# Moving the low-part split of each step's last weight block from GpSimd to VectorE, outside the output-projection steps of the second mixer

A Trainium2 kernel in raw Bass, reviewed for correctness before it was run.

## The reference

~~~python
import math
import jax
import jax.numpy as jnp
from jax import lax
import numpy as np
D_MODEL = 1024
BATCH = 1
SEQ = 256
DEPTH = 2
N_EVEN = (DEPTH + 1) // 2
N_ODD = DEPTH // 2
D_HYENA = D_MODEL // 2
HYENA_ORDER = 2
SHORT_CONV = 3
FILTER_EMB = 33
FILTER_ORDER = 64
DECAY_FAST_PCT = 0.3
DECAY_SLOW_PCT = 1.5
DECAY_TARGET = 1e-2
HEAD_DIM = 64
N_Q_HEADS = (D_MODEL - D_HYENA) // HEAD_DIM
N_KV_HEADS = 2
WINDOW = 128
BLOCK = 128
D_IN0 = (HYENA_ORDER + 1) * D_HYENA + (N_Q_HEADS + 2 * N_KV_HEADS) * HEAD_DIM
RWKV_HEAD = 64
RWKV_HEADS = D_MODEL // RWKV_HEAD
LORA_W = 64
LORA_A = 64
LORA_G = 160
GN_EPS = 64e-5
D_FF = 2816
NORM_EPS = 1e-6
kernel_name = 'hybrid_hyena_swa_rwkv7_macaron_encoder'
def rms_norm(x, g, eps=NORM_EPS):
    xf = x.astype(jnp.float32)
    y = xf * lax.rsqrt(jnp.mean(xf * xf, axis=-1, keepdims=True) + eps)
    return (y * g.astype(jnp.float32)).astype(x.dtype)
def swiglu(x, w_gate, w_up, w_down):
    return (jax.nn.silu(x @ w_gate) * (x @ w_up)) @ w_down
def alibi_slopes(n_heads):
    return 2.0 ** (-8.0 * jnp.arange(1, n_heads + 1, dtype=jnp.float32) / n_heads)
def hyena_filter(L, f1_w, f1_b, f2_w, f2_b, f3_w, f3_b, f4_w, sin_freq):
    f32 = jnp.float32
    pos = jnp.arange(L, dtype=f32)
    t = pos / max(L - 1, 1)
    bands = (FILTER_EMB - 1) // 2
    freqs = jnp.linspace(1e-4, bands - 1, bands, dtype=f32)
    ang = (2.0 * math.pi / L) * pos[:, None] * freqs[None, :]
    z = jnp.concatenate([t[:, None], jnp.cos(ang), -jnp.sin(ang)], axis=-1)
    freq = sin_freq.astype(f32)
    hf = jnp.sin(freq * (z @ f1_w.astype(f32) + f1_b.astype(f32)))
    hf = jnp.sin(freq * (hf @ f2_w.astype(f32) + f2_b.astype(f32)))
    hf = jnp.sin(freq * (hf @ f3_w.astype(f32) + f3_b.astype(f32)))
    hf = hf @ f4_w.astype(f32)
    deltas = jnp.abs(jnp.linspace(math.log(DECAY_TARGET) / DECAY_SLOW_PCT,
                                  math.log(DECAY_TARGET) / DECAY_FAST_PCT, D_HYENA, dtype=f32))
    window = jnp.exp(-t[:, None] * deltas[None, :])
    h_f = hf[:, :D_HYENA] * window
    h_b = hf[:, D_HYENA:] * window
    filt = jnp.concatenate([h_f[:1] + h_b[:1], h_f[1:], jnp.zeros((1, D_HYENA), f32), h_b[:0:-1]], axis=0)
    return filt / jnp.sum(jnp.abs(filt), axis=0, keepdims=True)
def hyena_mixer(u, conv_w, conv_b, f1_w, f1_b, f2_w, f2_b, f3_w, f3_b, f4_w, sin_freq, hy_bias):
    B, L, _ = u.shape
    up = jnp.pad(u, ((0, 0), (1, 1), (0, 0)))
    uc = up[:, :-2] * conv_w[0] + up[:, 1:-1] * conv_w[1] + up[:, 2:] * conv_w[2] + conv_b
    x0, x1, v = jnp.split(uc, HYENA_ORDER + 1, axis=-1)
    z = (v * x1).astype(jnp.float32)
    filt = hyena_filter(L, f1_w, f1_b, f2_w, f2_b, f3_w, f3_b, f4_w, sin_freq)
    n = 2 * L
    conv = jnp.fft.irfft(jnp.fft.rfft(z, n=n, axis=1) * jnp.fft.rfft(filt, n=n, axis=0)[None], n=n, axis=1)[:, :L]
    y = conv + z * hy_bias.astype(jnp.float32)
    return y.astype(u.dtype) * x0
def windowed_gqa(q, k, v, q_gain, k_gain, sink):
    f32 = jnp.float32
    B, L, Hq, D = q.shape
    G = Hq // N_KV_HEADS
    nb = L // BLOCK
    q = rms_norm(q, q_gain)
    k = rms_norm(k, k_gain)
    qb = q.reshape(B, nb, BLOCK, N_KV_HEADS, G, D)
    def band(t):
        tp = jnp.pad(t, ((0, 0), (BLOCK, BLOCK), (0, 0), (0, 0))).reshape(B, nb + 2, BLOCK, N_KV_HEADS, D)
        return jnp.concatenate([tp[:, :-2], tp[:, 1:-1], tp[:, 2:]], axis=2)
    kb, vb = band(k), band(v)
    s = jnp.einsum('bnqhgd,bnshd->bnhgqs', qb, kb).astype(f32) * (D ** -0.5)
    kpos = jnp.arange(3 * BLOCK) - BLOCK
    dist = jnp.arange(BLOCK)[:, None] - kpos[None, :]
    key_abs = jnp.arange(nb)[:, None] * BLOCK + kpos[None, :]
    valid = (jnp.abs(dist) <= WINDOW)[None] & ((key_abs >= 0) & (key_abs < L))[:, None, :]
    slopes = alibi_slopes(Hq).reshape(N_KV_HEADS, G)
    s = s - slopes[:, :, None, None] * jnp.abs(dist).astype(f32)
    s = jnp.where(valid[None, :, None, None], s, -1e30)
    sink_l = sink.astype(f32).reshape(N_KV_HEADS, G)[None, None, :, :, None, None]
    m = jnp.maximum(jnp.max(s, axis=-1, keepdims=True), sink_l)
    p = jnp.exp(s - m)
    p = p / (jnp.sum(p, axis=-1, keepdims=True) + jnp.exp(sink_l - m))
    o = jnp.einsum('bnhgqs,bnshd->bnqhgd', p.astype(vb.dtype), vb)
    return o.reshape(B, L, Hq * D)
def hyena_attention_mixer(h, w_in, conv_w, conv_b, f1_w, f1_b, f2_w, f2_b, f3_w, f3_b, f4_w,
                          sin_freq, hy_bias, q_gain, k_gain, sink, w_out):
    B, L, _ = h.shape
    u = h @ w_in
    n_hy = (HYENA_ORDER + 1) * D_HYENA
    n_q = N_Q_HEADS * HEAD_DIM
    n_kv = N_KV_HEADS * HEAD_DIM
    u_hy, q, k, v = jnp.split(u, [n_hy, n_hy + n_q, n_hy + n_q + n_kv], axis=-1)
    y_hy = hyena_mixer(u_hy, conv_w, conv_b, f1_w, f1_b, f2_w, f2_b, f3_w, f3_b, f4_w, sin_freq, hy_bias)
    y_at = windowed_gqa(q.reshape(B, L, N_Q_HEADS, HEAD_DIM), k.reshape(B, L, N_KV_HEADS, HEAD_DIM),
                        v.reshape(B, L, N_KV_HEADS, HEAD_DIM), q_gain, k_gain, sink)
    return jnp.concatenate([y_hy, y_at], axis=-1) @ w_out
def rwkv7_bidir_mixer(h, mu, w_r, w_k, w_v, w_o, w0, w1, w2, a0, a1, a2, g1, g2,
                      k_k, k_a, r_k, ln_w, ln_b):
    f32 = jnp.float32
    B, L, C = h.shape
    H, N = RWKV_HEADS, RWKV_HEAD
    hp = jnp.pad(h, ((0, 0), (1, 1), (0, 0)))
    xx = 0.5 * (hp[:, :-2] + hp[:, 2:]) - h
    xr, xw, xk, xv, xa, xg = (h + xx * mu[i] for i in range(6))
    r = (xr @ w_r).astype(f32)
    k = (xk @ w_k).astype(f32)
    v = (xv @ w_v).astype(f32)
    g = jax.nn.sigmoid(xg @ g1) @ g2
    lw = jnp.einsum('zblr,zrc->zblc', jnp.tanh(jnp.einsum('blc,zcr->zblr', xw, w1)), w2).astype(f32)
    w_log = -jax.nn.softplus(-(w0.astype(f32)[:, None, None, :] + lw)) - 0.5
    decay = jnp.exp(-jnp.exp(w_log))
    la = jnp.einsum('zblr,zrc->zblc', jnp.einsum('blc,zcr->zblr', xa, a1), a2).astype(f32)
    a = jax.nn.sigmoid(a0.astype(f32)[:, None, None, :] + la)
    kk = (k * k_k.astype(f32)).reshape(B, L, H, N)
    kk = (kk / jnp.maximum(jnp.linalg.norm(kk, axis=-1, keepdims=True), 1e-12)).reshape(B, L, C)
    k_dir = k[None] * (1.0 + (a - 1.0) * k_a.astype(f32))
    b_dir = kk[None] * a
    def time_major(t2):
        t2 = jnp.stack([t2[0], t2[1][:, ::-1]])
        return t2.reshape(2, B, L, H, N).transpose(2, 0, 1, 3, 4)
    def shared(t):
        return time_major(jnp.stack([t, t]))
    def step(S, inp):
        r_t, w_t, k_t, v_t, a_t, b_t = inp
        sa = jnp.einsum('zbhvk,zbhk->zbhv', S, a_t)
        S = S * w_t[..., None, :] + sa[..., :, None] * b_t[..., None, :] + v_t[..., :, None] * k_t[..., None, :]
        return S, jnp.einsum('zbhvk,zbhk->zbhv', S, r_t)
    xs = (shared(r), time_major(decay), time_major(k_dir), shared(v), shared(-kk), time_major(b_dir))
    _, ys = lax.scan(step, jnp.zeros((2, B, H, N, N), f32), xs)
    ys = ys.transpose(1, 2, 0, 3, 4)
    y = ys[0] + ys[1][:, ::-1]
    mean = jnp.mean(y, axis=-1, keepdims=True)
    var = jnp.mean(jnp.square(y - mean), axis=-1, keepdims=True)
    y = ((y - mean) * lax.rsqrt(var + GN_EPS)).reshape(B, L, C) * ln_w.astype(f32) + ln_b.astype(f32)
    k_bonus = 0.5 * (k_dir[0] + k_dir[1])
    bonus = jnp.sum((r * k_bonus * r_k.astype(f32).reshape(C)).reshape(B, L, H, N), axis=-1, keepdims=True) * v.reshape(B, L, H, N)
    y = y + bonus.reshape(B, L, C)
    return (y.astype(h.dtype) * g) @ w_o
def setup_inputs(seed: int = 0) -> dict:
    key = jax.random.key(seed)
    ks = iter(jax.random.split(key, 64))
    f32 = jnp.float32
    C, F = D_MODEL, D_FF
    def nrm(shape, scale):
        return scale * jax.random.normal(next(ks), shape, f32)
    def gain(shape):
        return 1.0 + 0.02 * jax.random.normal(next(ks), shape, f32)
    def unif(shape, lo, hi):
        return jax.random.uniform(next(ks), shape, f32, lo, hi)
    n_hy = (HYENA_ORDER + 1) * D_HYENA
    inp = {}
    inp['x'] = nrm((BATCH, SEQ, C), 1.0)
    inp['ffn1_norm'] = gain((DEPTH, C))
    inp['ffn1_wg'] = nrm((DEPTH, C, F), C ** -0.5)
    inp['ffn1_wu'] = nrm((DEPTH, C, F), C ** -0.5)
    inp['ffn1_wd'] = nrm((DEPTH, F, C), F ** -0.5)
    inp['mix_norm'] = gain((DEPTH, C))
    inp['ffn2_norm'] = gain((DEPTH, C))
    inp['ffn2_wg'] = nrm((DEPTH, C, F), C ** -0.5)
    inp['ffn2_wu'] = nrm((DEPTH, C, F), C ** -0.5)
    inp['ffn2_wd'] = nrm((DEPTH, F, C), F ** -0.5)
    inp['ab_w_in'] = nrm((N_EVEN, C, D_IN0), C ** -0.5)
    inp['ab_conv_w'] = nrm((N_EVEN, SHORT_CONV, n_hy), SHORT_CONV ** -0.5)
    inp['ab_conv_b'] = nrm((N_EVEN, n_hy), 0.02)
    inp['hy_f1_w'] = nrm((N_EVEN, FILTER_EMB, FILTER_ORDER), FILTER_EMB ** -0.5)
    inp['hy_f1_b'] = nrm((N_EVEN, FILTER_ORDER), 0.1)
    inp['hy_f2_w'] = nrm((N_EVEN, FILTER_ORDER, FILTER_ORDER), FILTER_ORDER ** -0.5)
    inp['hy_f2_b'] = nrm((N_EVEN, FILTER_ORDER), 0.1)
    inp['hy_f3_w'] = nrm((N_EVEN, FILTER_ORDER, FILTER_ORDER), FILTER_ORDER ** -0.5)
    inp['hy_f3_b'] = nrm((N_EVEN, FILTER_ORDER), 0.1)
    inp['hy_f4_w'] = nrm((N_EVEN, FILTER_ORDER, 2 * D_HYENA), FILTER_ORDER ** -0.5)
    inp['hy_sin_freq'] = gain((N_EVEN, FILTER_ORDER))
    inp['hy_bias'] = nrm((N_EVEN, D_HYENA), 1.0)
    inp['attn_q_norm'] = gain((N_EVEN, HEAD_DIM))
    inp['attn_k_norm'] = gain((N_EVEN, HEAD_DIM))
    inp['attn_sink'] = nrm((N_EVEN, N_Q_HEADS), 0.5)
    inp['ab_w_out'] = nrm((N_EVEN, C, C), C ** -0.5)
    inp['rw_mu'] = unif((N_ODD, 6, C), 0.0, 1.0)
    inp['rw_w_r'] = nrm((N_ODD, C, C), C ** -0.5)
    inp['rw_w_k'] = nrm((N_ODD, C, C), C ** -0.5)
    inp['rw_w_v'] = nrm((N_ODD, C, C), C ** -0.5)
    inp['rw_w_o'] = nrm((N_ODD, C, C), C ** -0.5)
    inp['rw_w0'] = unif((N_ODD, 2, C), -6.5, -1.5)
    inp['rw_w1'] = nrm((N_ODD, 2, C, LORA_W), C ** -0.5)
    inp['rw_w2'] = nrm((N_ODD, 2, LORA_W, C), 0.1 * LORA_W ** -0.5)
    inp['rw_a0'] = nrm((N_ODD, 2, C), 0.1)
    inp['rw_a1'] = nrm((N_ODD, 2, C, LORA_A), C ** -0.5)
    inp['rw_a2'] = nrm((N_ODD, 2, LORA_A, C), 0.1 * LORA_A ** -0.5)
    inp['rw_g1'] = nrm((N_ODD, C, LORA_G), C ** -0.5)
    inp['rw_g2'] = nrm((N_ODD, LORA_G, C), LORA_G ** -0.5)
    inp['rw_k_k'] = 0.85 + nrm((N_ODD, C), 0.02)
    inp['rw_k_a'] = gain((N_ODD, C))
    inp['rw_r_k'] = nrm((N_ODD, RWKV_HEADS, RWKV_HEAD), 0.1)
    inp['rw_ln_w'] = gain((N_ODD, C))
    inp['rw_ln_b'] = nrm((N_ODD, C), 0.02)
    return inp
def reference(x, ffn1_norm, ffn1_wg, ffn1_wu, ffn1_wd, mix_norm, ffn2_norm, ffn2_wg, ffn2_wu, ffn2_wd,
              ab_w_in, ab_conv_w, ab_conv_b, hy_f1_w, hy_f1_b, hy_f2_w, hy_f2_b, hy_f3_w, hy_f3_b,
              hy_f4_w, hy_sin_freq, hy_bias, attn_q_norm, attn_k_norm, attn_sink, ab_w_out,
              rw_mu, rw_w_r, rw_w_k, rw_w_v, rw_w_o, rw_w0, rw_w1, rw_w2, rw_a0, rw_a1, rw_a2,
              rw_g1, rw_g2, rw_k_k, rw_k_a, rw_r_k, rw_ln_w, rw_ln_b):
    for layer in range(DEPTH):
        x = x + 0.5 * swiglu(rms_norm(x, ffn1_norm[layer]), ffn1_wg[layer], ffn1_wu[layer], ffn1_wd[layer])
        h = rms_norm(x, mix_norm[layer])
        j = layer // 2
        if layer % 2 == 0:
            x = x + hyena_attention_mixer(h, ab_w_in[j], ab_conv_w[j], ab_conv_b[j], hy_f1_w[j], hy_f1_b[j],
                                          hy_f2_w[j], hy_f2_b[j], hy_f3_w[j], hy_f3_b[j], hy_f4_w[j],
                                          hy_sin_freq[j], hy_bias[j], attn_q_norm[j], attn_k_norm[j],
                                          attn_sink[j], ab_w_out[j])
        else:
            x = x + rwkv7_bidir_mixer(h, rw_mu[j], rw_w_r[j], rw_w_k[j], rw_w_v[j], rw_w_o[j], rw_w0[j],
                                      rw_w1[j], rw_w2[j], rw_a0[j], rw_a1[j], rw_a2[j], rw_g1[j], rw_g2[j],
                                      rw_k_k[j], rw_k_a[j], rw_r_k[j], rw_ln_w[j], rw_ln_b[j])
        x = x + 0.5 * swiglu(rms_norm(x, ffn2_norm[layer]), ffn2_wg[layer], ffn2_wu[layer], ffn2_wd[layer])
    return x
_drawn_inputs = setup_inputs
def setup_inputs(seed=0):
    import zlib
    import numpy as np
    out = dict(_drawn_inputs(seed))
    spreads = {}
    factors = {'ffn1_norm': 3.711,
     'ffn2_norm': 5.498,
     'hy_f1_b': 4.045,
     'hy_f2_b': 3.692,
     'hy_f3_b': 2.864,
     'hy_sin_freq': 8.0,
     'attn_q_norm': 8.0,
     'attn_k_norm': 8.0,
     'attn_sink': 8.0,
     'rw_w1': 22.18,
     'rw_w2': 8.0,
     'rw_a0': 3.636,
     'rw_a1': 4.308,
     'rw_a2': 4.324,
     'rw_k_k': 58.552,
     'rw_k_a': 28.126,
     'rw_ln_w': 57.64,
     'rw_ln_b': 60.104,
     'ab_conv_b': 6.253}
    for name, (base, spread) in spreads.items():
        noise = np.random.default_rng([zlib.crc32(name.encode()), seed]).standard_normal(out[name].shape)
        drawn = base * np.exp(spread * noise) if base else spread * noise
        out[name] = jnp.asarray(drawn.astype(out[name].dtype))
    for name, factor in factors.items():
        out[name] = (out[name] * factor).astype(out[name].dtype)
    return out
~~~

## The kernel before

This version passed the check below.

Parts that the change does not touch are left out, as marked.

~~~python
import math
from contextlib import ExitStack
import numpy as np
import concourse.bass as bass
from concourse import mybir
P = 128
C = 1024
L = 256
CT = C // P
F = 2816
FT = F // P
HT = 4
NQ, NKV, HD = 8, 2, 64
LORA_G = 160
CH = 64
NCH = L // CH
NU = 2 * NCH
BLK = CT * P
FILTER_EMB, FILTER_ORDER = 33, 64
DECAY = math.exp(-0.5)
FFN_STEPS = FT + 1
IN_STEPS, OUT_STEPS, RKV_STEPS, LORA_STEPS, O_STEPS = 6, 3, 8, 2, 4
IN_ORDER = [16, 12, 13, 14, 15, 17, 4, 8, 5, 9, 6, 10, 7, 11, 0, 1, 2, 3]
S_FFN = [0, 0, 0, 0]
S_FFN[0] = 0
S_IN = FFN_STEPS
S_OUT = S_IN + IN_STEPS
S_FFN[1] = S_OUT + OUT_STEPS
S_FFN[2] = S_FFN[1] + FFN_STEPS
S_RKV = S_FFN[2] + FFN_STEPS
S_LORA = S_RKV + RKV_STEPS
S_O = S_LORA + LORA_STEPS
S_FFN[3] = S_O + O_STEPS
STEPS = S_FFN[3] + FFN_STEPS
def blocks_in(s):
    for s0 in S_FFN:
        if s == s0:
            return 2
        if s == s0 + FT:
            return 1
    return {S_OUT + 2: 2, S_O + 3: 1}.get(s, 3)
_names = [("ffn1_norm", 2 * CT), ("mix_norm", 2 * CT), ("ffn2_norm", 2 * CT), ("conv_w", 3 * 12), ("conv_b", 12),
          ("hy_bias", HT), ("mu", 6 * CT), ("w0", 2 * CT), ("a0", 2 * CT), ("k_k", CT), ("k_a", CT), ("r_k", CT),
          ("ln_w", CT), ("ln_b", CT), ("q_gain", 1), ("k_gain", 1), ("sink", NQ), ("f_b", 3), ("freq", 1)]
COL = {}
# ... lines 46 to 49 left out
NPAR = _at
LEVELS = [2, 4, 8, 16, 32]
ARENA = 18390
_cn = [("ones", P), ("ident", P), ("istack", CH), ("blockones", P), ("sel", CT * 16), ("selt", CT * P), ("perm", P),
       ("first", 2 * CH), ("first_incl", 2 * P), ("strict_incl", 2 * P), ("level", len(LEVELS) * 2 * CH), ("reset", L)]
CC = {}
# ... lines 56 to 59 left out
NCONST = _at
_hn = [("cos", 2 * L), ("sin", 2 * L), ("icos", 2 * L), ("isin", 2 * L), ("dist", 2 * L), ("window", 2 * 512),
       ("feat", L)]
HC = {}
# ... lines 64 to 67 left out
NHC = _at
NFW = 3 * FILTER_ORDER + 2 * 512
def build(nc, io):
    fp32 = mybir.dt.float32
    f32r = mybir.dt.float32r
    ALU = mybir.AluOpType
    ACT = mybir.ActivationFunctionType
    AX = mybir.AxisListType
    xT, stream, par_d, const_d, hconst_d, fw_d, out = io
    ctx = ExitStack()
    with ctx:
        def sb(name, shape, dt=fp32):
            return ctx.enter_context(nc.sbuf_tensor(name, shape, dt))
        def sem(name):
            return ctx.enter_context(nc.semaphore(name))
        X = sb("X", [P, CT, L])
        h_offset = nc.sbuf_base
        HX = sb("HX", [P, CT, 2, L], f32r)
        HH, HL = HX[:, :, 0, :], HX[:, :, 1, :]
        XSQ = sb("XSQ", [P, CT, L])
        raw = sb("raw", [P, 2, 3 * BLK])
        w_offset = nc.sbuf_base
        WH = sb("WH", [P, 2, 3 * BLK], f32r)
        WL = sb("WL", [P, 2, 3 * BLK], f32r)
        p_offset = nc.sbuf_base
        PH = sb("PH", [P, 2, L], f32r)
        PL = sb("PL", [P, 2, L], f32r)
# ... lines 95 to 104 left out
        gu_bank = ctx.enter_context(nc.psum_tensor("gu_bank", [P, 2, 2, 512], fp32))
        bank = [gu_bank[:, i // 2, i % 2, :] for i in range(4)]
        bank += [ctx.enter_context(nc.psum_tensor(f"bank{i}", [P, 512], fp32))[:, :] for i in range(4, 8)]
        GU = bank[0:2]
        ST = bank[2]
        FST = bank[7]
        DN = bank[4:8]
# ... lines 112 to 116 left out
        raw_full = [sem("raw_full0"), sem("raw_full1")]
        hi_ready, hi_last = sem("hi_ready"), sem("hi_last")
        lo_ready, lo_last = sem("lo_ready"), sem("lo_last")
        gx_ready = sem("gx_ready")
        gsum_ready = sem("gsum_ready")
        blocks_done = sem("blocks_done")
        par_full, feat_full, x_full, ones_full, fw_full, win_full, dft_full, rest_full = (
            sem(f"{n}_full") for n in "par feat x ones fw win dft rest".split())
        hh_ready = sem("hh_ready")
        hl_ready = sem("hl_ready")
        sq_ready = sem("sq_ready")
        std_ready = sem("std_ready")
        rstd_ready = sem("rstd_ready")
        gs_ready = sem("gs_ready")
        sg_ready = sem("sg_ready")
        prod_ready = sem("prod_ready")
        ph_ready = sem("ph_ready")
        pl_ready = sem("pl_ready")
        x_ready = sem("x_ready")
        stored = sem("stored")
        block = ctx.enter_context(nc.Block())
        def parts(s):
            n = blocks_in(s) if isinstance(s, int) else 3
            return ((n - 1) * BLK, n * BLK) if n > 1 else (BLK // 2, BLK)
        def split_hi(act, s, slot=None, uses=None):
            slot = s % 2 if slot is None else slot
            cut, end = parts(s)
            act.wait_ge(raw_full[slot], 16 * (s // 2 + 1) if uses is None else uses)
            act.wait_ge(blocks_done, 3 * s - 3) if not (isinstance(s, int) and s < 2) else None
            nc.scalar.activation(WH[:, slot, :cut], raw[:, slot, :cut], ACT.Copy).then_inc(hi_ready, 1)
            nc.scalar.activation(WH[:, slot, cut:end], raw[:, slot, cut:end], ACT.Copy).then_inc(hi_last, 1)
        def split_lo(dve, s, slot=None):
            slot = s % 2 if slot is None else slot
            cut, _ = parts(s)
            dve.wait_ge(hi_ready, s + 1)
            nc.vector.tensor_tensor(WL[:, slot, :cut], raw[:, slot, :cut],
                                    WH[:, slot, :cut].bitcast(fp32), ALU.subtract).then_inc(lo_ready, 1)
        def split_last(pool, s, slot=None):
            slot = s % 2 if slot is None else slot
            cut, end = parts(s)
            pool.wait_ge(hi_last, s + 1)
            nc.gpsimd.tensor_tensor(WL[:, slot, cut:end], raw[:, slot, cut:end],
                                    WH[:, slot, cut:end].bitcast(fp32), ALU.subtract).then_inc(lo_last, 1)
        def pool_ffn(pool, s0):
            p0 = s0 % 2
            split_last(pool, s0)
            split_last(pool, s0 + 1)
            with pool.Fori(0, (FT - 2) // 2) as i:
                for u in range(2):
                    split_last(pool, s0 + 2 * i + (2 + u), slot=(p0 + u) % 2)
            split_last(pool, s0 + FT)
        def next_hi(act, s):
            if s < STEPS:
                split_hi(act, s)
        def next_lo(dve, s):
            if s < STEPS:
                split_lo(dve, s)
        def wait_block(pe, s, b):
            if b == 0:
                pe.wait_ge(lo_ready, s + 1)
            if b == blocks_in(s) - 1:
                pe.wait_ge(lo_last, s + 1)
        def three(out_ap, lo_off, slot, xh, xl, start, stop, rows=slice(0, P), m=P, **kw):
            wh = WH[rows, slot, lo_off:lo_off + m]
            wl = WL[rows, slot, lo_off:lo_off + m]
            nc.tensor.matmul(out_ap, wh, xh, start=start, stop=False, **kw)
            nc.tensor.matmul(out_ap, wh, xl, start=False, stop=False, **kw)
            return nc.tensor.matmul(out_ap, wl, xh, start=False, stop=stop, **kw)
        def project(out_ap, slot, b, inp=None, wait=None):
            xh, xl = inp if inp is not None else (HH, HL)
            for k in range(CT):
                if wait is not None:
                    wait(k)
                last = three(out_ap, b * BLK + k * P, slot, xh[:, k, :], xl[:, k, :], k == 0, k == CT - 1)
            return last
        def project_both(out, slot, b, wait=None):
            for k in range(CT):
                if wait is not None:
                    wait(k)
                w = b * BLK + k * P
                nc.tensor.matmul(out[:, :], WH[:, slot, w:w + P], HX[:, k, :, :].rearrange("p i t -> p (i t)"),
                                 start=k == 0, stop=False)
                last = nc.tensor.matmul(out[:, L:2 * L], WL[:, slot, w:w + P], HH[:, k, :], start=False, stop=k == CT - 1)
            return last
        def pe_down(pe, slot, b, par_, first, last=False):
# ... lines 202 to 209 left out
        def pe_ffn(pe, n, s0, q0):
            p0 = s0 % 2
            h0 = NORM_TILES[n]
            pe.wait_ge(lo_ready, s0 + 1)
            def wait_h(k):
                pe.wait_ge(hl_ready, h0 + k + 1)
            project_both(bank[0], p0, 0, wait=wait_h).then_inc(blocks_done, 1)
            pe.wait_ge(lo_last, s0 + 1)
            project_both(bank[1], p0, 1).then_inc(blocks_done, 1)
            if n == 0:
                pe.wait_ge(ones_full, 16)
# ... lines 221 to 223 left out
            def step(s, f, slot, first=False):
                pe.wait_ge(lo_ready, s + 1)
                if not (isinstance(f, int) and f < 2):
                    pe.wait_ge(gsum_ready, q0 + f - 1)
                o = (slot - p0) % 2
                project_both(bank[2 * o], slot, 0).then_inc(blocks_done, 1)
                project_both(bank[2 * o + 1], slot, 1).then_inc(blocks_done, 1)
                pe.wait_ge(lo_last, s + 1)
                pe.wait_ge(pl_ready, q0 + f)
                if n == 0 and first:
                    pe.wait_ge(flt_h, 1)
                pe_down(pe, slot, 2, (slot - p0 + 1) % 2, first)
            step(s0 + 1, 1, (p0 + 1) % 2, first=True)
            with pe.Fori(0, (FT - 2) // 2) as i:
                for u in range(2):
                    f = 2 * i + (2 + u)
                    step(s0 + f, f, (p0 + u) % 2)
            pe.wait_ge(lo_ready, s0 + FT + 1)
            pe.wait_ge(lo_last, s0 + FT + 1)
            pe.wait_ge(pl_ready, q0 + FT)
            pe_down(pe, (s0 + FT) % 2, 0, (FT - 1) % 2, False, last=True)
# ... lines 245 to 269 left out
        def dve_norm_in(dve, n, gain):
            for k in range(CT):
                dve.wait_ge(hh_ready, NORM_TILES[n] + k + 1)
                nc.vector.scalar_tensor_tensor(out=HL[:, k, :], in0=X[:, k, :], scalar=pcol(gain[0], gain[1] + k),
                                               in1=HH[:, k, :].bitcast(fp32), op0=ALU.mult, op1=ALU.subtract)\
                    .then_inc(hl_ready, 1)
        def act_root(act, n, st_wait):
# ... lines 277 to 283 left out
        def act_ffn(act, n, s0, q0):
            p0 = s0 % 2
            next_hi(act, s0 + 1)
            if n == 0:
# ... lines 288 to 347 left out
        NORM_TILES = [0, CT, 2 * CT, 3 * CT, None, 4 * CT]
# ... lines 349 to 357 left out
        HRI = place(4 * 512).rearrange("p (i k c) -> p i k c", i=2, k=2)
        TM = XSQ[:, :, :].rearrange("p k t -> p (k t)").rearrange("p (i c) -> p i c", i=4)
        U3 = place(4 * (L + 2)).rearrange("p (m t) -> p m t", t=L + 2)
        UQ = place(6 * L).rearrange("p (m t) -> p m t", t=L)
        UC = place(12 * L).rearrange("p (m t) -> p m t", t=L)
        YRI = [a[:, n:n + 4, :].rearrange("p m t -> p (m t)").rearrange("p (k c) -> p k c", k=2) for a, n in ((UQ, 0), (UC, 4))]
        ZT = place(2 * 512).rearrange("p (a c) -> p a c", a=2)
        QN = place(4 * L).rearrange("p (m t) -> p m t", t=L)
        KN = place(2 * L).rearrange("p (m t) -> p m t", t=L)
        PT = place(2 * 512).rearrange("p (o b q) -> p o b q", o=2, b=2)
# ... lines 368 to 370 left out
        AH, AL = hx2[:, :, 0, :], hx2[:, :, 1, :]
        at[0] = HC["window"]
        SC = place(2 * 512).rearrange("p (o a k) -> p o a k", o=2, a=2)
        EX = place(2 * 512).rearrange("p (o a k) -> p o a k", o=2, a=2)
        VT = place(2 * P).rearrange("p (a c) -> p a c", a=2)
        assert at[0] <= NHC + NFW
        at[0] = NHC + NFW + 4 * 512
        HFB = place(4 * 512).rearrange("p (i a c) -> p i a c", i=2, a=2)
        ABS = place(4 * 512).rearrange("p (i a c) -> p i a c", i=2, a=2)
        HSD = place(4 * 512).rearrange("p (i a c) -> p i a c", i=2, a=2)
        FARG = place(3 * L).rearrange("p (i t) -> p i t", i=3)
        FHID = place(3 * L).rearrange("p (i t) -> p i t", i=3)
        RN = sg[0:16, :, :]
# ... lines 384 to 396 left out
        FO = FILTER_ORDER
        INV2PI = 1.0 / (2.0 * math.pi)
        ROUND = 1.5 * 2.0 ** 23
        PI2 = [6.28125, float(np.float32(2 * math.pi - 6.28125))]
        PI2.append(2 * math.pi - PI2[0] - PI2[1])
        SLOPES = [2.0 ** (-8.0 * (h + 1) / NQ) for h in range(NQ)]
# ... lines 403 to 511 left out
        def dve_filter_window(dve, own):
# ... lines 513 to 522 left out
            nc.vector.tensor_tensor(HSD[:, 0, :, :], HFB[:, 0, :, :], HFB[:, 1, :, :], ALU.add)
            nc.vector.tensor_tensor(HSD[:, 1, :, :], HFB[:, 0, :, :], HFB[:, 1, :, :], ALU.subtract).then_inc(flt_sum, 1)
            dve.wait_ge(flt_mm, 5)
            nc.vector.reciprocal(hy_rnorm, bank[3][:, 0:HT]).then_inc(flt_rn, 1)
        def dve_filter_out(dve, own):
            dve.wait_ge(flt_mm, 6)
            own(nc.vector.memset(U3[:, :, 0:1], 0.0))
            own(nc.vector.memset(U3[:, :, L + 1:L + 2], 0.0))
        UB = [GU[0], GU[1], bank[3]]
        BCAST = [bank[4], bank[4], bank[5], bank[5], bank[6]]
        SPEC = [[bank[6], bank[7]], [bank[4], bank[5]]]
        OUTB = [bank[3], bank[0], bank[1], bank[2]]
        def half(b, m):
            return b[:, (m % 2) * L:(m % 2) * L + L]
        def pe_mix0(pe):
# ... lines 538 to 604 left out
            def spectrum(k):
                pe.wait_ge(zt_ready, HT)
                for i in range(2):
                    for a in range(2):
# ... lines 609 to 634 left out
            def out(k, m):
                b = (0 if k >= HT else 4) + m // 2
                xh, xl = (AH[:, k - HT, :], AL[:, k - HT, :]) if k >= HT else (HH[:, k, :], HL[:, k, :])
                return three(half(OUTB[m // 2], m), b % 3 * BLK + (m % 2 * HT + k % HT) * P, (S_OUT + b // 3) % 2, xh, xl,
                             k == HT and m % 2 == 0, k == HT - 1, skip_group_check=True)
            wait_block(pe, S_OUT, 0)
            wait_block(pe, S_OUT, 2)
            pe.wait_ge(zt_ready, HT)
            pe.wait_ge(u_ready, 18)
            for k in range(HT, CT):
                pe.wait_ge(mix_hl, k - HT + 1)
                for m in range(6):
                    last = out(k, m)
# ... lines 648 to 650 left out
            for c in range(HT):
# ... lines 652 to 654 left out
                last.then_inc(yi_done, 1)
            wait_block(pe, S_OUT + 1, 0)
            for k in range(HT, CT):
                for m in (6, 7):
                    last = out(k, m)
            last.then_inc(blocks_done, 1)
            wait_block(pe, S_OUT + 1, 2)
            wait_block(pe, S_OUT + 2, 0)
            wait_block(pe, S_OUT + 2, 1)
            for ks, ms in (((0,), range(8)), ((1,), range(8)), ((2, 3), range(4)), ((2, 3), range(4, 8))):
                for k in ks:
                    pe.wait_ge(mix_hl, HT + k + 1)
                    for m in ms:
                        last = out(k, m)
# ... lines 669 to 677 left out
        def act_mix0(act):
            A = nc.scalar.activation
# ... lines 680 to 734 left out
        def dve_mix0(dve, own):
# ... lines 736 to 743 left out
            def evacuate(j):
                dve.wait_ge(blocks_done, 3 * S_IN + j + 1)
                m = IN_ORDER[j]
                dst = U3[:, (j - 6) % 4, 1:L + 1] if m < 12 else UQ[:, m - 12, :]
# ... lines 748 to 791 left out
            def values(t):
                dve.wait_ge(mix_hh, t + 1)
                tt(AL[:, t, :], bank[2][:, 0:L], AH[:, t, :].bitcast(fp32), ALU.subtract).then_inc(mix_hl, 1)
            def times_filter(k):
                dve.wait_ge(zf_done, k + 1)
# ... lines 797 to 832 left out
            for c in range(HT):
                if c >= 2:
                    dve.wait_ge(mix_hh, HT + c - 1)
                y = ymix[:, c % 2, :]
                own(ts(y, UC[:, 8 + c, :], pcol("hy_bias", c), None, ALU.mult))
# ... lines 838 to 844 left out
        R, K, V = (place(CT * L) for _ in range(3))
        LW = place(2 * CT * L)
# ... lines 847 to 849 left out
        AG = place(2 * CT * L)
        mixparts = nc.alloc_sbuf_tensor_at("mixparts", [P, 2, CT, L], f32r, offset=arena_offset + 4 * ag_at)
        PARTS = [(HH, HL), (mixparts[:, 0], mixparts[:, 1])]
        h_at = at[0]
        H = place(CT * (L + 2)).rearrange("p (k t) -> p k t", t=L + 2)
        XX = XSQ
        xi = work[:, :, :, :].rearrange("p i o t -> p (i o) t")
        XI = [xi] * 4 + [XI4, XI5]
        KSQ = xi
        at[0] = h_at
        KK = place(CT * L + 16)[:, 0:CT * L]
        CI = place(2 * L)
        HID = CI.rearrange("p (i t) -> p i t", i=2)
# ... lines 863 to 876 left out
        CE = splace(2 * L, fixed)
        AR = [a.rearrange("p u (i t) -> p u i t", i=2) for a in pair(NU, 2 * CH)]
        BQ = pair(NU, 2 * CH)
        AQ, KTK, BTK = pair(), pair(), pair()
        VTK = pair(NCH)
        QF = per_unit(pools=fixed)
        RCH, UCH, SCH0, SCH1 = (per_unit(2, pools=fixed) for _ in range(4))
        SCH = (SCH0, SCH1)
        BB, KD = ([splace(2 * L), splace(2 * L)] for _ in range(2))
        TQ = splace(2 * NU * CH).rearrange("p (z i c s) -> p z i c s", z=2, i=2, c=NCH)
        ABD = splace(NU * CH).rearrange("p (z c s) -> p z c s", z=2, c=NCH)
        zpools = [[scan3, 4 * L, 0]] + odd + fixed
        XL = [splace(NU * CH).rearrange("p (z c s) -> p z c s", z=2, c=NCH) for _ in LEVELS]
        ZB = [splace(NU * CH, zpools).rearrange("p (z c s) -> p z c s", z=2, c=NCH) for _ in LEVELS[:-1]]
        ZB.append(splace(NU * CH // 2, zpools).rearrange("p (z c s) -> p z c s", z=2, c=NCH))
        VC = per_unit(NCH)
        E2, E3 = (splace(2 * L) for _ in range(2))
        E1, KAT = CE, E2
        TMPK = splace(L)
        RB = TMPK
        etot = [small[:, 40:48], small[:, 48:56]]
        omk = small[:, 24:24 + CT]
        GH, GL = sb("GH", [P, 2, L], f32r), sb("GL", [P, 2, L], f32r)
# ... lines 900 to 930 left out
        MIXES = [0, 2, 3, 1, 4, 5]
        OUTS = [CT, CT, CT, 1, 1, 2]
        FIRST = [0, CT, 2 * CT, 24, 25, 26]
# ... lines 934 to 1066 left out
        ZBANK, DBANK, BQBANK = (bank[0], bank[3]), (bank[1], bank[2]), (bank[5], bank[7])
# ... lines 1068 to 1153 left out
        def act_etot(act, t, p):
            A = nc.scalar.activation
# ... lines 1156 to 1207 left out
        def dve_prefix(dve, own, t):
            tt, z2 = nc.vector.tensor_tensor, slice(L, 2 * L)
            if not (isinstance(t, int) and t == 0):
                dve.wait_ge(e_ready, 4 * t)
                dve.wait_ge(al_ready, 2 * t)
# ... lines 1213 to 1215 left out
            own.settle()
            own(tt(CE[:, 0:L], CI[:, 0:L], tile_of(LW, t, 0), ALU.subtract))
            p1 = CE[:, z2].rearrange("p (c t) -> p c t", c=NCH)
            own(nc.vector.tensor_copy(small[:, 32:36], p1[:, :, CH - 1]))
            own.settle()
            own(tt(p1, small[:, 32:36].rearrange("p (c o) -> p c o", o=1).broadcast_to([P, NCH, CH]), p1, ALU.subtract))
            own.settle()
            tt(CI[:, z2], CE[:, z2], tile_of(LW, t, 1), ALU.add).then_inc(c_ready, 1)
        def dve_kb(dve, own, t, p):
            tt = nc.vector.tensor_tensor
            dve.wait_ge(ka_ready, t + 1)
            if not (isinstance(t, int) and t < 2):
                dve.wait_ge(tr_done, 3 * t - 3)
            for z in range(2):
# ... lines 1230 to 1297 left out
                        dve_uc(dve, t - 1, n)
                    dve.wait_ge(d_done, 10 * t + 2 * n + z + 1)
                    dve.wait_ge(t_ready, 12 * t + 2 * n + z + 1)
                    b = LEVELS[n]
                    if n < len(LEVELS) - 1:
                        tq = both_sides(TQ[:, z], b, late(z))
                        tt(tq, tq, DBANK[z][:, 0:L].rearrange("p (i k b) -> p i k b", i=2, b=b), ALU.add).then_inc(t_ready, 1)
                    else:
                        tt(side(QF[:, z * NCH:(z + 1) * NCH, :].rearrange("p u s -> p (u s)"), n, late(z)),
                           side(TQ[:, z, 1].rearrange("p c s -> p (c s)"), n, late(z)),
                           DBANK[z][:, P:L].rearrange("p (k b) -> p k b", b=b), ALU.add).then_inc(t_ready, 1)
                if ahead and n == 0:
                    dve_prefix(dve, own, t + 1)
                if ahead and n == 1:
                    dve_kb(dve, own, t + 1, q)
                if n == 3:
                    if chunks:
                        dve_yt(dve, t - 1)
                    if ahead:
                        dve_alpha(dve, t + 1, q)
                    dve_bonus(dve, t)
                if ahead and n == 4:
                    dve_rb(dve, t + 1)
        def pool_mix0(pool):
            def gate(c):
                pool.wait_ge(cz_ready, 2 * c + 2)
                nc.gpsimd.tensor_tensor(UC[:, 8 + c, :], UC[:, 8 + c, :], UC[:, 4 + c, :], ALU.mult).then_inc(z_ready, 1)
            for s in range(4):
                split_last(pool, S_IN + s)
            gate(0)
            split_last(pool, S_IN + 4)
            gate(1)
            split_last(pool, S_IN + 5)
            gate(2)
            gate(3)
            for s in range(S_OUT, S_FFN[1]):
                split_last(pool, s)
        def pool_mixes(pool):
            split_last(pool, S_RKV)
            pool.wait_ge(hx_ready, 1)
            for n in range(2):
                for k in range(CT):
                    nc.gpsimd.tensor_scalar(XI[4 + n][:, k, :], XX[:, k, :], pcol("mu", MIXES[4 + n] * CT + k), None, ALU.mult)\
                        .then_inc(pool_own, 1)
                    if k % 3 == 2:
                        split_last(pool, S_RKV + 1 + 4 * n + k // 3)
                for k in range(CT):
                    pool.wait_ge(pool_own, n * CT + k + 1)
                    nc.gpsimd.tensor_tensor(XI[4 + n][:, k, :], XI[4 + n][:, k, :], H[:, k, 1:L + 1], ALU.add)\
                        .then_inc(xp_ready, 1)
                    if k % 4 == 3:
                        split_last(pool, S_RKV + 3 + 4 * n + k // 4)
            split_last(pool, S_LORA + 1)
        def pool_last(pool):
            pool.wait_ge(hi_ready, S_O + 2)
            pool.wait_ge(lo_ready, S_O + 1)
            slot = (S_O + 1) % 2
            cut, _ = parts(S_O + 1)
            nc.gpsimd.tensor_tensor(WL[:, slot, :cut], raw[:, slot, :cut], WH[:, slot, :cut].bitcast(fp32), ALU.subtract)\
                .then_inc(lo_ready, 1)
            for s in range(S_O + 1, S_FFN[3]):
                split_last(pool, s)
        def pool_operands(pool, t, p, part):
            g = nc.gpsimd.tensor_tensor
            if part == 0:
                pool.wait_ge(kd_ready, t + 1)
                pool.wait_ge(e_ready, 4 * t + 2)
                g(BB[p], BB[p], E3, ALU.mult).then_inc(be_ready, 1)
            else:
                if not (isinstance(t, int) and t == 0):
                    pool.wait_ge(bo_done, t)
                g(TMPK, KD[p][:, 0:L], KD[p][:, L:2 * L], ALU.add).then_inc(tm_ready, 1)
                pool.wait_ge(tm_ready, t + 1)
                g(KD[p], KD[p], E3, ALU.mult).then_inc(be_ready, 1)
        def pool_tile(pool, t, p, ahead):
            for n in range(len(LEVELS)):
                for z in range(2):
                    if n == 0:
                        pool.wait_ge(abd_ready, 2 * t + z + 1)
                    nc.gpsimd.tensor_tensor(XL[n][:, z], ABD[:, z], mask64("level", (z * len(LEVELS) + n) * CH), ALU.mult)\
# ... lines 1378 to 1381 left out
        def act_mix1(act):
            s0 = S_RKV
            A = nc.scalar.activation
            act_root(act, 4, (st_ready, 2))
# ... lines 1386 to 1395 left out
            for i in range(6):
                for m in range(OUTS[i]):
                    g = FIRST[i] + m
                    if g % 3 == 0 and s0 + g // 3 + 1 < S_O:
                        next_hi(act, s0 + g // 3 + 1)
                    act.wait_ge(blocks_done, 3 * s0 + g + 1)
# ... lines 1402 to 1430 left out
            for i, dst in enumerate((LW, AG)):
                for m in range(CT):
                    for z in range(2):
                        if m == CT - 1 and z == 1:
                            act.wait_ge(blocks_done, 3 * (S_LORA + 1) + 2 + i)
                        else:
                            act.wait_ge(lr_done, q + 1 - i)
# ... lines 1438 to 1444 left out
            def act_step(t, p, c, a):
                act_tile(act, t, p, c, a)
                if not c:
                    next_hi(act, S_O)
            tiles(act_step)
            act.wait_ge(e_ready, 4 * CT)
            for i in range(NCH):
                act_s(act, CT - 1, 1, i)
                if i < 2:
                    act_squares_y(act, ((0, 1, 2, 3), (4, 5, 6))[i])
            next_hi(act, S_O + 1)
            act_groupnorm(act)
        def dve_mix1(dve, own):
            V_ = nc.vector
# ... lines 1459 to 1468 left out
            own.settle()
            stt(out=XX[:, :, :], in0=XX[:, :, :], scalar=0.5, in1=H[:, :, 1:L + 1], op0=ALU.mult, op1=ALU.subtract)\
                .then_inc(hx_ready, 1)
            dve.wait_ge(hx_ready, 1)
# ... lines 1473 to 1478 left out
            def lo(i, k):
                dve.wait_ge(mx_hh, CT * i + k + 1)
                tt(PARTS[i % 2][1][:, k, :], XI[i][:, k, :], PARTS[i % 2][0][:, k, :].bitcast(fp32), ALU.subtract)\
                    .then_inc(mx_hl, 1)
            mix(0)
# ... lines 1484 to 1486 left out
            for i in range(6):
                for m in range(OUTS[i]):
# ... lines 1489 to 1491 left out
                    if i >= 3:
                        dve.wait_ge(lr_hi, g - 23)
                        hi, lo_, o = (PH, PL, i - 3) if i < 5 else (GH, GL, m)
                        tt(lo_[:, o, :], HID[:, o, :], hi[:, o, :].bitcast(fp32), ALU.subtract).then_inc(lr_lo, 1)
                    else:
                        lo(i + 1, m)
# ... lines 1498 to 1515 left out
            dve.wait_ge(lr_ready, 9)
            dve.wait_ge(lo_last, S_O)
            dve_prefix(dve, own, 0)
            dve.wait_ge(blocks_done, 3 * S_O)
            dve_kb(dve, own, 0, 0)
            dve_alpha(dve, 0, 0)
# ... lines 1522 to 1540 left out
        MB = [bank[0], bank[1], bank[2], bank[3]]
        OB = [bank[6], bank[7], bank[4], bank[5]]
        YSQ = LW[:, 0:CT * L].rearrange("p (j t) -> p j t", t=L)
# ... lines 1544 to 1573 left out
        def pe_groupnorm(pe):
            pe.wait_ge(lo_ready, S_O + 1)
            pe_gate(pe, (0, 1, 2, 3))
            pe_mean(pe, (CT - 1,))
# ... lines 1578 to 1586 left out
            spread_rstd(1)
            pe.wait_ge(lo_last, S_O + 1)
            pe.wait_ge(lo_ready, S_O + 2)
            pe.wait_ge(gn_root, 1)
            for k in range(CT):
# ... lines 1592 to 1611 left out
        def act_groupnorm(act):
            A = nc.scalar.activation
# ... lines 1614 to 1619 left out
            for j in range(CT):
                act_mixed(act, j, HT)
            for s in (2, 3, 4):
                next_hi(act, S_O + s)
        def dve_groupnorm(dve, own):
            tt, stt = nc.vector.tensor_tensor, nc.vector.scalar_tensor_tensor
            def gated(js):
                for j in js:
                    if j < CT - 2:
                        dve.wait_ge(g_done, 2 * (j // 2) + 2)
                    else:
                        dve.wait_ge(blocks_done, 3 * S_O + 2)
                    dve.wait_ge(gn_sq, j + 1)
                    dve.wait_ge(gn_af, j + 1)
# ... lines 1634 to 1655 left out
            for s in (2, 3, 4):
                next_lo(dve, S_O + s)
            for part, (js, done) in enumerate((((0, 1), 6), ((2,), 8), ((3,), 12))):
                dve.wait_ge(blocks_done, 3 * S_O + done)
                for j in js:
                    last = tt(X[:, 2 * j:2 * j + 2, :], OB[j][:, :].rearrange("p (a n) -> p a n", a=2),
# ... lines 1662 to 1664 left out
        def _(sp):
# ... lines 1666 to 1672 left out
            fetch(X[:, :, :], xT, x_full)
            sp.dma_start(raw[:, 0, 0:2 * BLK], stream[0, :, 0:2 * BLK]).then_inc(raw_full[0], 16)
            fetch(fw[:, 3 * FO:NFW], fw_d[:, 3 * FO:NFW], fw_full)
            fetch(*hpart("window", HC["feat"]), win_full)
            fetch(cst[:, 0:P], const_d[:, 0:P], ones_full)
            sp.dma_start(raw[:, 1, :], stream[1]).then_inc(raw_full[1], 16)
            fetch(*hpart("cos", HC["icos"]), dft_full)
            fetch(*hpart("icos", HC["window"]), rest_full)
            fetch(cst[:, P:NCONST], const_d[:, P:NCONST], rest_full)
            def load(s, u):
                sp.dma_start(raw[:, u, :], stream[s]).then_inc(raw_full[u], 16)
            for first, end in ((2, S_O + 1), (S_O + 1, STEPS)):
                if first == S_O + 1:
                    sp.wait_ge(t_ready, 12 * CT)
                    sp.wait_ge(qf_ready, 2 * CT)
                n = (end - first) // 2
                if n <= 0:
                    continue
                with sp.Fori(0, n) as i:
                    for u in range(2):
                        sp.wait_ge(lo_ready, 2 * i + (first - 1 + u))
                        sp.wait_ge(lo_last, 2 * i + (first - 1 + u))
                        load(2 * i + (first + u), (first + u) % 2)
                for s in range(first + 2 * n, end):
                    sp.wait_ge(lo_ready, s - 1)
                    sp.wait_ge(lo_last, s - 1)
                    load(s, s % 2)
            sp.wait_ge(x_ready, 3 * len(NORM_TILES))
# ... lines 1701 to 1710 left out
            pe_mix1(pe)
            pe_ffn(pe, 5, S_FFN[3], 3 * FT)
        @block.scalar
        def _(act):
            act.wait_ge(eps_ready, 1)
            nc.scalar.activation(small[:, 60:61], eps6[:, 0:1], ACT.Sin)
            act_filter_sin(act, 0)
            next_hi(act, 0)
            act_filter_sin(act, 1)
            act_norm_in(act, 0, ("ffn1_norm", 0))
            act_filter_sin(act, 2)
            act_squares(act)
            act_ffn(act, 0, S_FFN[0], 0)
            act_norm_in(act, 1, ("mix_norm", 0))
            act_mix0(act)
            next_hi(act, S_OUT + 3)
            act_norm_in(act, 2, ("ffn2_norm", 0))
            act_ffn(act, 2, S_FFN[1], FT)
            act_norm_in(act, 3, ("ffn1_norm", CT))
            act_ffn(act, 3, S_FFN[2], 2 * FT)
            act.wait_ge(x_ready, 12)
            act_squares(act)
            act_mix1(act)
            act_norm_in(act, 5, ("ffn2_norm", CT))
            act_ffn(act, 5, S_FFN[3], 3 * FT)
        @block.gpsimd
        def _(pool):
            pool_ffn(pool, S_FFN[0])
            pool_mix0(pool)
            pool_ffn(pool, S_FFN[1])
            pool_ffn(pool, S_FFN[2])
            pool_mixes(pool)
            pool.wait_ge(kk_ready, 1)
            pool.wait_ge(blocks_done, 3 * S_O)
            for zb in ZB[:-1]:
                last = nc.gpsimd.memset(zb, 0.0)
            last.then_inc(zb_clear, 1)
            for part in range(2):
                pool_operands(pool, 0, 0, part)
            def pool_step(t, p, c, a):
                pool_tile(pool, t, p, a)
                if not c:
                    split_last(pool, S_O)
            tiles(pool_step)
            pool_last(pool)
            pool_ffn(pool, S_FFN[3])
        @block.vector
        def _(dve):
            own = Own(dve, dve_own)
            nc.vector.memset(eps6[:, 0:1], 1e-6)
            nc.vector.memset(eps6[:, 1:2], 64e-5).then_inc(eps_ready, 1)
            dve.wait_ge(par_full, 16)
            dve_filter(dve, own)
            next_lo(dve, 0)
            dve_norm_in(dve, 0, ("ffn1_norm", 0))
            dve_ffn(dve, 0, S_FFN[0], 0)
            dve_residual(dve, S_FFN[0] + FT, 0.5)
            dve_norm_in(dve, 1, ("mix_norm", 0))
            dve_mix0(dve, own)
            next_lo(dve, S_OUT + 3)
            dve_out(dve, S_OUT)
            dve_norm_in(dve, 2, ("ffn2_norm", 0))
            dve_ffn(dve, 2, S_FFN[1], FT)
            dve_residual(dve, S_FFN[1] + FT, 0.5)
            dve_norm_in(dve, 3, ("ffn1_norm", CT))
            dve_ffn(dve, 3, S_FFN[2], 2 * FT)
            dve_residual(dve, S_FFN[2] + FT, 0.5)
            dve_mix1(dve, own)
            dve_norm_in(dve, 5, ("ffn2_norm", CT))
            dve_ffn(dve, 5, S_FFN[3], 3 * FT)
            dve_residual(dve, S_FFN[3] + FT, 0.5)
def _consts():
    c = np.zeros((P, NCONST), np.float32)
# ... lines 1784 to 1787 left out
    put("istack", np.tile(np.eye(CH), (2, 1)))
# ... lines 1789 to 1795 left out
    for z in range(2):
        pair = (t // 2 == s // 2) & ((t > s) if z == 0 else (t < s))
        before = (s < t) if z == 0 else (s > t)
        incl = np.tile((before | (s == t)).T * 1.0, (2, 1))
        put("first", np.tile(pair * 1.0, (2, 1)), z * CH)
        put("first_incl", np.concatenate([np.tile(pair.T * 1.0, (2, 1)), incl], 1), z * P)
        put("strict_incl", np.concatenate([np.tile(before.T * 1.0, (2, 1)), incl], 1), z * P)
        for n, b in enumerate(LEVELS):
            m = (t // (2 * b) == s // (2 * b)) & ((t // b > s // b) if z == 0 else (t // b < s // b))
            put("level", np.tile(m * 1.0, (2, 1)), (z * len(LEVELS) + n) * CH)
    put("reset", np.tile((np.arange(L) % CH != 0) * 1.0, (P, 1)))
# ... lines 1807 to 1829 left out
def _blocks(i):
# ... lines 1831 to 1841 left out
    def lay(s0, blocks):
        for k, b in enumerate(blocks):
            st[s0 + k // 3, :, k % 3] = b
    lay(S_IN, [col(i["ab_w_in"][0], m) for m in IN_ORDER])
    def halves(w, m, half):
        return np.concatenate([col(w, m + u).reshape(P, CT, P)[:, 4 * half:4 * half + 4] for u in range(2)], 1).reshape(P, BLK)
    lay(S_OUT, [halves(i["ab_w_out"][0], 2 * b, half) for half in (1, 0) for b in range(CT // 2)])
    lay(S_RKV, [col(i[f"rw_w_{k}"][0], m) for k in "rkv" for m in range(CT)])
    both = lambda w: np.concatenate([w[0], w[1]], axis=-1)
    g1, g2 = i["rw_g1"][0], i["rw_g2"][0]
    g2b = np.zeros((P, C), np.float32)
    g2b[:LORA_G - P] = g2[P:]
    lay(S_LORA, [col(both(i["rw_w1"][0]), 0), col(both(i["rw_a1"][0]), 0), col(g1, 0),
                 col(g1, 1, LORA_G - P), i["rw_w2"][0].reshape(P, C), i["rw_a2"][0].reshape(P, C)])
    lay(S_O, [g2[:P], g2b] + [col(i["rw_w_o"][0], m) for m in range(CT)])
    return st.reshape(STEPS, P, 3 * BLK)
def _params(i):
# ... lines 1859 to 1869 left out
    c[:, COL["q_gain"]] = np.tile(i["attn_q_norm"][0], 2)
    c[:, COL["k_gain"]] = np.tile(i["attn_k_norm"][0], 2)
# ... lines 1872 to 1889 left out
def kernel(**inputs):
# ... lines 1891 to 1894 left out
    io = [nc.dram_tensor(n, a.shape, mybir.dt.float32, kind="ExternalInput").ap() for n, a in arrays.items()]
    io.append(nc.dram_tensor("out", (P, CT, L), mybir.dt.float32, kind="ExternalOutput").ap())
# ... lines 1897 to 1901 left out
~~~

## The change

Every streamed weight step is split into a rounded high part and a residual low part. Until now VectorE computed most of the low part and GpSimd the remainder. This version lets `split_lo` on VectorE compute the whole low part, raising `lo_ready` after the first range and `lo_last` after the second, so GpSimd keeps only its gating, mixing and scan work. For steps `S_O` to `S_FFN[3] - 1`, where VectorE is busy with the scan or the group norm, the last block stays on GpSimd through `split_last` and `pool_last`.

~~~diff
--- before.py
+++ after.py
@@ -146,26 +146,23 @@
             nc.scalar.activation(WH[:, slot, :cut], raw[:, slot, :cut], ACT.Copy).then_inc(hi_ready, 1)
             nc.scalar.activation(WH[:, slot, cut:end], raw[:, slot, cut:end], ACT.Copy).then_inc(hi_last, 1)
         def split_lo(dve, s, slot=None):
             slot = s % 2 if slot is None else slot
-            cut, _ = parts(s)
+            cut, end = parts(s)
             dve.wait_ge(hi_ready, s + 1)
             nc.vector.tensor_tensor(WL[:, slot, :cut], raw[:, slot, :cut],
                                     WH[:, slot, :cut].bitcast(fp32), ALU.subtract).then_inc(lo_ready, 1)
+            if isinstance(s, int) and S_O <= s < S_FFN[3]:
+                return
+            dve.wait_ge(hi_last, s + 1)
+            nc.vector.tensor_tensor(WL[:, slot, cut:end], raw[:, slot, cut:end],
+                                    WH[:, slot, cut:end].bitcast(fp32), ALU.subtract).then_inc(lo_last, 1)
         def split_last(pool, s, slot=None):
             slot = s % 2 if slot is None else slot
             cut, end = parts(s)
             pool.wait_ge(hi_last, s + 1)
             nc.gpsimd.tensor_tensor(WL[:, slot, cut:end], raw[:, slot, cut:end],
                                     WH[:, slot, cut:end].bitcast(fp32), ALU.subtract).then_inc(lo_last, 1)
-        def pool_ffn(pool, s0):
-            p0 = s0 % 2
-            split_last(pool, s0)
-            split_last(pool, s0 + 1)
-            with pool.Fori(0, (FT - 2) // 2) as i:
-                for u in range(2):
-                    split_last(pool, s0 + 2 * i + (2 + u), slot=(p0 + u) % 2)
-            split_last(pool, s0 + FT)
         def next_hi(act, s):
             if s < STEPS:
                 split_hi(act, s)
         def next_lo(dve, s):
@@ -1321,34 +1318,20 @@
         def pool_mix0(pool):
             def gate(c):
                 pool.wait_ge(cz_ready, 2 * c + 2)
                 nc.gpsimd.tensor_tensor(UC[:, 8 + c, :], UC[:, 8 + c, :], UC[:, 4 + c, :], ALU.mult).then_inc(z_ready, 1)
-            for s in range(4):
-                split_last(pool, S_IN + s)
-            gate(0)
-            split_last(pool, S_IN + 4)
-            gate(1)
-            split_last(pool, S_IN + 5)
-            gate(2)
-            gate(3)
-            for s in range(S_OUT, S_FFN[1]):
-                split_last(pool, s)
+            for c in range(HT):
+                gate(c)
         def pool_mixes(pool):
-            split_last(pool, S_RKV)
             pool.wait_ge(hx_ready, 1)
             for n in range(2):
                 for k in range(CT):
                     nc.gpsimd.tensor_scalar(XI[4 + n][:, k, :], XX[:, k, :], pcol("mu", MIXES[4 + n] * CT + k), None, ALU.mult)\
                         .then_inc(pool_own, 1)
-                    if k % 3 == 2:
-                        split_last(pool, S_RKV + 1 + 4 * n + k // 3)
                 for k in range(CT):
                     pool.wait_ge(pool_own, n * CT + k + 1)
                     nc.gpsimd.tensor_tensor(XI[4 + n][:, k, :], XI[4 + n][:, k, :], H[:, k, 1:L + 1], ALU.add)\
                         .then_inc(xp_ready, 1)
-                    if k % 4 == 3:
-                        split_last(pool, S_RKV + 3 + 4 * n + k // 4)
-            split_last(pool, S_LORA + 1)
         def pool_last(pool):
             pool.wait_ge(hi_ready, S_O + 2)
             pool.wait_ge(lo_ready, S_O + 1)
             slot = (S_O + 1) % 2
@@ -1734,12 +1717,9 @@
             act_norm_in(act, 5, ("ffn2_norm", CT))
             act_ffn(act, 5, S_FFN[3], 3 * FT)
         @block.gpsimd
         def _(pool):
-            pool_ffn(pool, S_FFN[0])
             pool_mix0(pool)
-            pool_ffn(pool, S_FFN[1])
-            pool_ffn(pool, S_FFN[2])
             pool_mixes(pool)
             pool.wait_ge(kk_ready, 1)
             pool.wait_ge(blocks_done, 3 * S_O)
             for zb in ZB[:-1]:
@@ -1752,9 +1732,8 @@
                 if not c:
                     split_last(pool, S_O)
             tiles(pool_step)
             pool_last(pool)
-            pool_ffn(pool, S_FFN[3])
         @block.vector
         def _(dve):
             own = Own(dve, dve_own)
             nc.vector.memset(eps6[:, 0:1], 1e-6)
~~~

## The check

The check is the build for the chip, then a run in the instruction-level simulator with its race detector on. The run must end, and the outputs must be finite and agree with the reference within bounds. The ways it can end:

A. it passes
B. a data race: two accesses to the same memory (SBUF, PSUM or DRAM) that nothing orders, a PSUM bank conflict among them
C. a semaphore race: a wait that different increments can meet, or an increment or clear that is not ordered with a wait and can change what the wait sees
D. deadlock or hang: instructions wait on each other for ever, whether the build finds the cycle, the simulator stops, or the run times out
E. NaN or inf turns up in an output or on the way
F. wrong values: finite, but they differ from the reference by more than the check allows
G. a read of memory that was never written or still holds another tile's data, or an access out of bounds
H. the build refuses the kernel: no space, an operand or instruction that the hardware rules do not allow, or a check of the builder such as low-precision accumulation
I. the chip stops the program with an error

## The review, before the run

Step numbers: S_IN=23, S_OUT=29, S_FFN[1]=32, S_FFN[2]=55, S_RKV=78, S_LORA=86, S_O=88, S_FFN[3]=92, STEPS=115.

**Counts.** `lo_last` must rise once per step. VectorE covers 0–87 and 92–114. GpSimd covers 88 in `pool_step` and 89–91 in `pool_last`. The early return `S_O <= s < S_FFN[3]` matches. Loop expressions are not ints, so they take the full path. The total is right.

**Deadlock.** The new `dve.wait_ge(hi_last, s + 1)` follows a wait on `hi_ready`. ScalarE issues the two activations back to back with no wait between them, so VectorE gains no new dependency. Waits on `lo_last` in PE and SP come with `lo_ready` for the same step. `dve.wait_ge(lo_last, S_O)` is now met by VectorE itself.

**Buffers.** For the steps now on VectorE, `WL[cut:end]` of step s was last read by PE at s-2 or earlier. `hi_last` carries ScalarE's `blocks_done >= 3*s - 3`, so the overwrite is ordered. `raw` is refilled only after both `lo_ready` and `lo_last`. Ranges still come from `parts`, including one-block and two-block steps, and dtypes match the existing subtract.

**Ordering GpSimd no longer gets from `hi_last`.**
- `gate(c)` has `cz_ready`.
- `pool_mixes` has `hx_ready`, from a VectorE that has passed `par_full` and the earlier FFNs.
- The `ZB` memset and the scan have `blocks_done >= 264`. PE reaches that only after `lo_last >= 88`, so VectorE has finished with odd slot 1.
- In the other direction, VectorE learns of GpSimd's reads of `H` and `XX` through `xp_ready`, then ScalarE's `mx_hh`. The exact lines are not shown.

**Two producers on one semaphore.** `lo_last` used to have GpSimd as its only incrementer, so its value named a step. It now passes from VectorE to GpSimd and back.

- *VectorE (step 87, value 88) to GpSimd (step 88).* This is closed by `pool.wait_ge(blocks_done, 3 * S_O)`: PE has consumed step 87 by then.
- *GpSimd (step 91, value 92) to VectorE (step 92, value 93).* VectorE runs `next_lo(dve, S_O + 4)` after waiting `hi_ready` and `hi_last >= 93`.
  - ScalarE's `split_hi` for 92 waits for its load and `blocks_done >= 3*92-3 = 273 = 3*S_O + 9`. That covers steps 88–90 only.
  - The load of 92 waits `lo_last >= 91`, again steps up to 90.
  - GpSimd's `split_last(91)` waits only `hi_last >= 92`. No line shown makes VectorE wait for it.

The last two increments are therefore unordered. With `lo_last` at 91, VectorE's increment for step 92 can make it 92 before GpSimd has written `WL[:, 1, BLK//2:BLK]` for step 91. Two waits can be met by the wrong increment:
- PE's wait for step 91, the single block holding output tile 7, needs `lo_last >= 92`.
- SP's load of step 93 into `raw` slot 1 also needs `lo_last >= 92`, while GpSimd may still be reading that slot.

In practice GpSimd probably finishes first, since PE still has tiles 4–6 to run, so values may come out right. The order rests on timing alone.

By contrast, `lo_ready` already had two producers, and both handovers are guarded. `pool_last` contains `pool.wait_ge(lo_ready, S_O + 1)`. PE waits `lo_ready >= S_O + 2` before the output blocks whose `blocks_done` releases step 90. The return of `lo_last` has no such guard.

The pair would be ordered if the hidden part of `pe_groupnorm` made PE wait for step 91 before raising `blocks_done` to 273. The VectorE thresholds 6, 8 and 12 suggest PE runs the blocks in order: tile 6 raises the ninth count, and only then is step 91 waited for.

**Numerics.** The arithmetic is the same subtract on another engine, so no change is expected.

Least trusted place: `lo_last` between GpSimd's step `S_O + 3` and VectorE's step `S_FFN[3]`.

A 24%, B 8%, C 60%, D 3%, E 0.5%, F 2%, G 1%, H 1%, I 0.5%

Forecast: C

## The result

The version failed with a semaphore race.

~~~text
SemaphoreRace: DVE (I-10814) increments semaphore 105:lo_last from 92 to 93 and is not ordered after SP (I-10937)'s wait for it >= 92, which can be met by Pool (I-8998) (incremented it to 92) and also by this update: on hardware the wait may pass after either.
~~~

## The repair

A later version passed the same check. Against the failing version:

~~~diff
--- before.py
+++ after.py
@@ -148,18 +148,20 @@
         def split_lo(dve, s, slot=None):
             slot = s % 2 if slot is None else slot
             cut, end = parts(s)
             dve.wait_ge(hi_ready, s + 1)
             nc.vector.tensor_tensor(WL[:, slot, :cut], raw[:, slot, :cut],
                                     WH[:, slot, :cut].bitcast(fp32), ALU.subtract).then_inc(lo_ready, 1)
             if isinstance(s, int) and S_O <= s < S_FFN[3]:
                 return
             dve.wait_ge(hi_last, s + 1)
+            if isinstance(s, int) and s == S_FFN[3]:
+                dve.wait_ge(lo_last, s)
             nc.vector.tensor_tensor(WL[:, slot, cut:end], raw[:, slot, cut:end],
                                     WH[:, slot, cut:end].bitcast(fp32), ALU.subtract).then_inc(lo_last, 1)
         def split_last(pool, s, slot=None):
             slot = s % 2 if slot is None else slot
             cut, end = parts(s)
             pool.wait_ge(hi_last, s + 1)
             nc.gpsimd.tensor_tensor(WL[:, slot, cut:end], raw[:, slot, cut:end],
                                     WH[:, slot, cut:end].bitcast(fp32), ALU.subtract).then_inc(lo_last, 1)
         def next_hi(act, s):
~~~

## Why

**The fault.** The change gives `lo_last` two producers. With `S_O = 88` and `S_FFN[3] = 92`, VectorE increments it for steps 0 to 87, GpSimd for 88 to 91, and VectorE again from 92. Step s is meant to bring the value to s + 1, and the totals are right. What is missing is an order between GpSimd's last increment and VectorE's next one.

GpSimd's increment to 92 is the last trip of `for s in range(S_O + 1, S_FFN[3])` in `pool_last`, with s = 91. Its only shown wait for that step is `pool.wait_ge(hi_last, s + 1)`, that is, `hi_last >= 92`.

VectorE's increment to 93 comes from `next_lo(dve, S_O + s)` with s = 4. It waits `hi_ready >= 93` and `hi_last >= 93`. These show that ScalarE has finished the high parts of steps 91 and 92. They say nothing of GpSimd's subtract for step 91.

The older waits behind step 92 fall one step short too. Its load needs `lo_last >= 91`. ScalarE's `split_hi` for 92 needs `blocks_done >= 3 * 92 - 3 = 273 = 264 + 9`, and the run shows that this does not imply GpSimd's increment either.

**The message.** In SP's second loop `first = 89`, so the wait value is `2 * i + 88 + u`. It is 92 at i = 2, u = 0, the trip that loads step 93 into `raw` slot 1. The first loop and its remainder never wait for more than 87.

SP means "GpSimd has finished step 91, so slot 1 may be refilled". If VectorE's increment came first, it would take the value from 91 to 92 and pass the same wait. In the simulated run GpSimd came first, so the message reads "from 92 to 93". The checker objects because nothing forces that order.

**The repair.** One condition and one wait remove the fault: `if isinstance(s, int) and s == S_FFN[3]:` and `dve.wait_ge(lo_last, s)`. VectorE now waits for 92 before it issues the instruction that carries its own increment. At that point only GpSimd can have brought the value to 92, so any wait for 92 or more implies that step 91 is split.

This is a cure and not a silencing, because it adds the missing order between the two producers. It needs only this one step, since later increments come from VectorE alone. It closes no cycle in the shown lines: GpSimd needs `hi_last >= 92`, which ScalarE has raised before VectorE's wait for 93 can pass.

The opposite handover needed nothing. Step 87 belongs to VectorE and step 88 to GpSimd, and `pool.wait_ge(blocks_done, 3 * S_O)` stands between them. The repair leaves it alone and the version passes.

The line `dve.wait_ge(hi_last, s + 1)`, the early return for `S_O` to 91, and the removal of `pool_ffn` and of the `split_last` calls in the mixers are unchanged by the repair. They move the work correctly. They are the occasion of the fault, but none of them is wrong by itself.

**Not settled.** The message names SP's wait only. `wait_block` would make PE wait for the same value for step 91, but any lines of `pe_groupnorm` that do so are left out. Whether the failing version's outputs were right is not shown.

## On a chip

It could do harm: if VectorE finished its part of step 92 before GpSimd finished step 91, SP could refill `raw` slot 1 while GpSimd still reads it, and the low weights of step 91 could be wrong. This rests on the code, the tool's words "on hardware the wait may pass after either", and the Trainium skill's page "Trainium Architecture — The Big Picture", by which engines run in parallel and synchronise only through semaphores. How often the timing would go that way on a chip is not run.

## The review in hindsight

The review was right, and the deciding step was to treat `lo_last` as having lost its single producer: "It now passes from VectorE to GpSimd and back." It then checked each handover by its numbers instead of stopping at the correct total.

For the return it set `hi_last >= 92` on GpSimd against `hi_last >= 93` on VectorE, traced the load of 92 to `lo_last >= 91` and `split_hi` to `blocks_done >= 273`, and found nothing that implies step 91 is split. It named SP's load of step 93, which is the wait in the message.

It also named a PE wait for 92. The message neither confirms nor denies that one. Its reservation that hidden lines of `pe_groupnorm` might order the pair was fair, and the run settled it.

## What to carry to other kernels

When work that raises a counting semaphore moves to another engine for some steps only, check each handover between the producers and not only the total. Before the new producer's first increment, look for a wait that implies the old producer's last one; a wait on the stage before, such as `hi_last`, does not, unless that stage itself waited, directly or through others, for the old producer's last increment. The Trainium skill's page "DMA: Bandwidth & Descriptors" reports the same kind of error on trn2: two DMAs in flight on one semaphore let a wait pass early, until each in-flight buffer had its own.
